# A change to a kernel

A Trainium2 kernel in raw Bass. Each change is traced through the code before it is run; then its result is given, and at the end why.

## The inputs

From the reference program:

~~~python
D_MODEL = 1024
BATCH = 1
SEQ = 256
DEPTH = 2
HEAD_DIM = 64
MEM_LEN = 256
MEM_HEADS = 4
MEM_WIDTH = MEM_HEADS * HEAD_DIM
MIX_WIDTH = D_MODEL
CONV_CH = MIX_WIDTH - MEM_WIDTH
CONV_WIDTH = 31
SWA_Q_HEADS = 12
SWA_KV_HEADS = 4
SWA_GROUP = SWA_Q_HEADS // SWA_KV_HEADS
SWA_Q_WIDTH = SWA_Q_HEADS * HEAD_DIM
SWA_KV_WIDTH = SWA_KV_HEADS * HEAD_DIM
WINDOW = 128
BLOCK = 128
D_FF_DENSE = 2816
N_EXPERTS = 8
TOP_K = 2
D_FF_EXPERT = 3584
N_EVEN = (DEPTH + 1) // 2
N_ODD = DEPTH // 2
RMS_EPS = 1e-6
LN_EPS = 1e-5
ALIBI_MAX_BIAS = 8.0
NEG_INF = -1e30
ROT_DIM = HEAD_DIM // 4
ROPE_THETA = 500000.0
DIL_GROUPS = ((128, 1), (512, 4), (2048, 16))
HEADS_PER_DIL_GROUP = 2
N_HEADS_A = len(DIL_GROUPS) * HEADS_PER_DIL_GROUP
N_HEADS_B = 6
N_HEADS_M = 4
MOBA_BLOCK = 256
MOBA_TOPK = 3
MOBA_Q_CHUNK = 32
N_MEM = 256
D_FF = 4 * D_MODEL
N_BRANCH = 3
WIDTH_A = N_HEADS_A * HEAD_DIM
WIDTH_A_OUT = HEADS_PER_DIL_GROUP * HEAD_DIM
WIDTH_B = N_HEADS_B * HEAD_DIM
def setup_inputs(seed=0):
    out = dict(first_inputs(seed))
    for name, value in second_inputs(seed + 1).items():
        if name != "x":
            out[name + "_2"] = value
    return out
def setup_inputs(seed=0):
    import zlib
    import numpy as np
    out = dict(_drawn_inputs(seed))
    spreads = {}
    factors = {'mem_norm_g': 4.192,
     'mem_k_norm_g': 8.0,
     'cv_memq_norm_g': 8.0,
     'sw_q_norm_g': 3.449,
     'sw_k_norm_g': 3.804,
     'sw_memq_norm_g': 8.0,
     'norm_mix_2': 3.961,
     'norm_mem_2': 8.0}
    for name, (base, spread) in spreads.items():
        noise = np.random.default_rng([zlib.crc32(name.encode()), seed]).standard_normal(out[name].shape)
        drawn = base * np.exp(spread * noise) if base else spread * noise
        out[name] = jnp.asarray(drawn.astype(out[name].dtype))
    for name, factor in factors.items():
        out[name] = (out[name] * factor).astype(out[name].dtype)
    return out
~~~

## The kernel

This version passes the check below. Parts that the changes do not touch are left out, as marked.

~~~python
import numpy as np
import concourse.bass as bass
from concourse import mybir
from contextlib import ExitStack
F32, F32R, I32 = mybir.dt.float32, mybir.dt.float32r, mybir.dt.int32
ACT, ALU, AX = mybir.ActivationFunctionType, mybir.AluOpType, mybir.AxisListType
P = 128
T = 2
S = T * P
D = 1024
KD = D // P
HD = 64
# ... lines 13 to 20 left out
NE, FFE = 8, 3584
KE = FFE // P
FF2 = 4096
TURN = 8
MAXJOB = 2 * TURN + 2
REALJOBS = NE + 3
SLOTS = 4
# ... lines 28 to 30 left out
LOOK = 3
QKV2 = 2560
TILES_SMX = 6
TILES = TILES_SMX + 4
BIG = 3.0e38
FULL = [2, 2, 2, 2]
PANELS_A = 3 * 4 + 2 + 4 + 8 + (FF1 // 256) * 4 + 2 * (FF1 // 256) + 12 + 8
PANELS_M = (FFE // 256) * 4 + 2 * (KE // 2)
PANELS_B = 4 + 11 * 4 + 6 + 8 + 8 * 4 + 2 * 16
EXTRA = 2
EXTRA_AT = 4 + 11 * 4 + 1
# ... lines 42 to 47 stand in the diff
SMALL = dict(mem_g=8, cvn=8, cvf=8, swn=8, swf=8, bglu=12, dww=FC * STEPS * QT, dwb=FC, lng=FC, lnb=FC,
             memk=1, cvq=1, swmq=1, swq=1, swk=1, sinks=12, router=KD * NE, norms2=48)
CONST = dict(ident=P, tri=P, ones=P, iota=P, slope=12, low=64,
             dist=2 * S, win=2 * S, dil4=2 * S, dil16=2 * S, causal=2 * S, cosx=T * 16, sinx=T * 16)
def columns(table):
    at, out = 0, {}
    for name, n in table.items():
        out[name] = (at, n)
        at += n
# ... lines 57 to 64 left out
def score_slots(plan):
    owner, out, done = [None] * TILES, [], 0
    for i, (at, n) in enumerate(plan):
# ... lines 68 to 76 left out
def steps_of(parts):
    return [(i, j, j == n - 1) for i, n in enumerate(parts) for j in range(n)]
# ... lines 79 to 83 left out
def build(nc, d):
    ctx = ExitStack()
    with ctx:
        cursor = [16512]
        def sb(name, shape, dt, at=None):
# ... lines 89 to 106 left out
        mhi = sb("mhi", [P, KE, P], F32R, region)
        mlo = sb("mlo", [P, KE, P], F32R, region + 14336)
# ... lines 109 to 122 left out
        mbuf = sb("mbuf", [P, T, D], F32)
# ... lines 124 to 139 left out
        x2hi = sb("x2hi", [P, KD, S], F32R, hn_at)
        x2lo = sb("x2lo", [P, KD, S], F32R, smx_at)
        shifted = [sb(f"shifted{c}", [P, QT, 2 * WIDE], F32, at) for c, at in enumerate(
            (region + 1024, region + 11264, region + 33536))]
        wst = [sb(f"wst{c}", [P, 2, STEPS, QT, QC], F32, at) for c, at in enumerate(
# ... lines 145 to 161 left out
        n2 = sb("n2", [P, 24], F32)
# ... lines 163 to 186 left out
        class Signals:
            def __init__(self, q):
# ... lines 189 to 192 left out
                self.used = sem(q + "used")
                self.free = sem(q + "free")
                self.tdone = sem(q + "tdone")
                self.thi = sem(q + "thi")
                self.tfree = sem(q + "tfree")
# ... lines 198 to 200 left out
                self.nhn = sem(q + "nhn")
# ... lines 202 to 224 left out
        A, B = Signals("a_"), Signals("b_")
# ... lines 226 to 265 left out
        s_chain = sem("s_chain")
# ... lines 267 to 276 left out
        s_picks = sem("s_picks")
# ... lines 278 to 286 left out
        s_res = sem("s_res")
        s_par = sem("s_par")
# ... lines 289 to 297 left out
        def home(w, p):
# ... lines 299 to 304 left out
            before = p - 1
# ... lines 306 to 313 left out
        class Walk:
# ... lines 315 to 326 left out
            def at(self, kind, plus=0):
                v = self.n[kind] + plus
                return v if self.it is None else self.it * self.per[kind] + v
            def loop(self, it, per):
                self.it, self.per, self.begin = it, per, dict(self.n)
            def after(self, turns):
                self.it, self.n = turns, dict(self.begin)
# ... lines 334 to 382 left out
        def _(e):
# ... lines 384 to 392 left out
            e.dma_start(mbuf[:, :, :], d["mem"].rearrange("(t p) n -> p t n", p=P)).then_inc(s_in[3], 16)
# ... lines 394 to 419 left out
            e.wait_ge(A.tdone, 8)
            e.dma_start(mbuf[:, :, :], d["mem2"].rearrange("(t p) n -> p t n", p=P)).then_inc(s_mem2, 16)
            e.wait_ge(s_masks, 16)
            for c in range(2):
                for j in range(TURN, REALJOBS):
                    e.dma_start(d[f"kept{c}"][j * P:(j + 1) * P, :], co("dist")).then_inc(s_fill, 16)
            rest = PANELS_A - first
            turns = rest // SLOTS
            with e.Fori(0, turns) as k:
                for i in range(SLOTS):
                    p = first + i
                    e.wait_ge(A.lo, k * SLOTS + (p + 1))
                    e.dma_start(raw[:, p % SLOTS, :], d["w1"][bass.ds(k * SLOTS + p, 1)].rearrange("a p n -> p (a n)")
                                ).then_inc(A.raw[p % SLOTS], 16)
            done = first + turns * SLOTS
            panels(A, lambda i: d["w1"][done + i], PANELS_A - done, done)
            hout = d["out"].rearrange("(t p) n -> p t n", p=P)
            def expert_panel(expert, panel, slot, split):
                e.wait_ge(A.lo, split)
                e.dma_start(deep[:, slot, :], d["wm"][bass.ds(expert * PANELS_M + panel, 1)].rearrange("a p n -> p (a n)")
                            ).then_inc(s_deep[slot], 16)
            for i in range(DEEP):
                expert_panel(0, i, i, PANELS_A + SLOTS)
            e.wait_ge(s_tab, 1)
            turns = e.value_load(tab[0:1, 0:1], min_val=1, max_val=2)
            split = PANELS_A + SLOTS + 1
            with e.Fori(0, turns) as it:
                for x in range(TURN):
                    expert = e.value_load(tab[0:1, bass.ds(it * TURN + (x + 1), 1)], min_val=0, max_val=NE)
                    for p in range(DEEP, PANELS_M):
                        expert_panel(expert, p, p % DEEP, it * (TURN * PANELS_M) + (x * PANELS_M + p - DEEP + split))
                    follower = e.value_load(tab[0:1, bass.ds(it * TURN + (x + 2), 1)], min_val=0, max_val=NE)
                    for i in range(DEEP):
                        expert_panel(follower, i, i, it * (TURN * PANELS_M) + ((x + 1) * PANELS_M - DEEP + split + i))
            def later_panel(i, panel, split):
                e.wait_ge(B.lo, split)
                e.dma_start(raw[:, i, :], d["wm"][bass.ds(panel, 1)].rearrange("a p n -> p (a n)")).then_inc(B.raw[i], 16)
# ... lines 457 to 464 left out
            e.wait_ge(B.zrdy, 2)
            e.dma_start(mbuf[:, 0, :], d["gfin"]).then_inc(s_gf, 16)
            for t in range(T):
                e.wait_ge(B.nhn, t + 1)
# ... lines 469 to 473 left out
        def _(e):
# ... lines 475 to 485 left out
            w = Walk(e, A)
# ... lines 487 to 515 left out
            R = scratch
# ... lines 517 to 529 left out
            def step(ins):
# ... lines 531 to 533 left out
            def summed(dst, src):
                for n in (4, 2):
                    step(e.tensor_tensor(src[..., 0:n], src[..., 0:n], src[..., n:2 * n], ALU.add))
                step(e.tensor_tensor(dst, src[..., 0], src[..., 1], ALU.add))
            e.wait_ge(s_who, 1)
            step(e.tensor_tensor(tmp, tmp, whose, ALU.mult))
            summed(off, tmp)
            step(e.tensor_scalar(off, off, float(P), 1000.0, ALU.mult, ALU.add))
            pos_t = pos.rearrange("p (t n) -> p t n", t=T)
            step(e.tensor_tensor(both, whose_t, pos_t.unsqueeze(2).to_broadcast(all_jobs), ALU.mult))
            summed(jobpos[:, :, :], both)
            step(e.tensor_tensor(jobpos[:, :, :], jobpos[:, :, :], off.unsqueeze(1).to_broadcast([P, T, MAXJOB]),
                                 ALU.subtract))
            e.sem_inc(s_jobs)
            step(e.tensor_scalar(top_one, rank, 0.5, 1.0, ALU.is_lt, ALU.mult))
            step(e.tensor_tensor(top_two, chosen, top_one, ALU.subtract))
            step(e.tensor_scalar(first, first, float(P), -1000.0, ALU.mult, ALU.add))
            place_t = place.rearrange("p (t n) -> p t n", t=T)
            step(e.tensor_tensor(place_t, pos_t, first.unsqueeze(1).to_broadcast([P, T, NE]), ALU.add))
            e.wait_ge(s_ra, 1)
            step(e.tensor_tensor(gate, gate, chosen, ALU.mult))
            for a, (mask_of, what) in enumerate(((top_one, place), (top_two, place), (top_one, gate), (top_two, gate))):
                step(e.tensor_tensor(picked[:, :, a, :], mask_of.rearrange("p (t n) -> p t n", t=T),
                                     what.rearrange("p (t n) -> p t n", t=T), ALU.mult))
            summed(picks[:, :, :], picked)
            total_t = total.rearrange("p (t a) -> p t a", a=1)
            step(e.tensor_tensor(total_t, picks[:, :, 2:3], picks[:, :, 3:4], ALU.add))
            step(e.tensor_tensor(total, total, halfneg[:, 0:1].to_broadcast([P, T]), ALU.pow))
            step(e.tensor_tensor(total, total, total, ALU.mult))
            step(e.tensor_tensor(picks[:, :, 2:4], picks[:, :, 2:4], total.unsqueeze(2).to_broadcast([P, T, 2]), ALU.mult))
            step(e.tensor_copy(rows_of[:, :, :], picks[:, :, 0:2]))
            e.sem_inc(s_picks)
# ... lines 566 to 571 stand in the diff
                e.wait_ge(s_picks, c + 2)
                for t in range(T):
                    for a in range(2):
                        e.indirect_dma_start(back[:, c, t, a, :], None, d[f"kept{c}"][0:REALJOBS * P, :],
                                             bass.IndirectOffsetOnAxis(ap=rows_of[:, t, a:a + 1], axis=0)
                                             ).then_inc(s_back[c], 16)
            w = Walk(e, B)
            for l in range(2):
# ... lines 580 to 594 left out
        def _(e):
            act = nc.scalar.activation
            def split_to(w, target):
                while w.split < target:
                    p = w.split
                    w.split += 1
                    slots, loaded, first = w.ring
                    depth = len(loaded)
                    slot, base = (p - first) % depth, 16 * ((p - first) // depth + 1)
                    if w.lead is not None and p < DEEP:
                        slots, slot = deep, p
                        e.wait_ge(s_deep[p], w.lead)
                    else:
                        e.wait_ge(loaded[slot], base if w.it is None else w.it * (16 * w.per["p"] // depth) + base)
                    hi, _, before = home(w, p)
                    q = before + SLOTS + 1
                    e.wait_ge(w.s.used, q if w.it is None else w.it * w.per["p"] + q)
                    act(hi, slots[:, slot, :], ACT.Copy).then_inc(w.s.hi, 1)
            def chunk(w, np_, last):
                w.n["p"] += np_
                split_to(w, min(w.n["p"] + LOOK, last))
                w.n["g"] += 1
            def complete(w):
                e.wait_ge(w.s.used, w.at("p", SLOTS))
# ... lines 619 to 627 left out
            def turned(w, gain, out=None):
                e.wait_ge(w.s.used, w.at("p", SLOTS))
                for q in range(4):
                    turned_group(w, q, gain, out)
            def turned_group(w, q, gain, out=None):
                e.wait_ge(w.s.tdone, w.at("t", 1))
                bank = TB[w.n["t"] % 2]
                for kk in range(2):
                    k = 2 * q + kk
                    i = act((xhi if out is None else out)[:, k, :], bank[:, kk * S:(kk + 1) * S], ACT.Copy,
                            scale=1.0 if gain is None else gain(k))
                i.then_inc(w.s.thi, 1)
                w.n["t"] += 1
            def turned_early(w, gain, out=None):
                for q in range(2):
                    split_to(w, min(w.n["p"] + 4 + q, last))
                    turned_group(w, q, gain, out)
            def turned_late(w, gain, out=None):
                for q in range(2, 4):
                    turned_group(w, q, gain, out)
# ... lines 648 to 654 left out
            def turned_heads(w, groups):
                for dst, n, scale in groups:
                    e.wait_ge(w.s.tdone, w.at("t", 1))
                    bank = TB[w.n["t"] % 2][:, 0:n * S].rearrange("p (a s) -> p a s", s=S)
                    act(dst[:, :, 0:P], bank[:, :, 0:P], ACT.Copy, scale=scale).then_inc(w.s.thi, 1)
# ... lines 660 to 779 left out
            e.wait_ge(w.s.used, w.at("p", SLOTS))
# ... lines 781 to 817 left out
            for q in range(2):
                turned_group(w, q, lambda k: sp("cvf", k, 1))
# ... lines 820 to 822 left out
            for c in range(FF1 // 256):
                chunk(w, 4, last)
# ... lines 825 to 829 left out
            split_to(w, w.n["p"] + LOOK + 1)
            e.wait_ge(s_frdy, FF1 // 256)
            squares(w, mbuf, (s_mem2, 16))
            chunk(w, FF1 // 256, last)
            turned_early(w, lambda k: sp("swn", k, 1))
            chunk(w, FF1 // 256, last)
# ... lines 836 to 845 left out
            chunk(w, 4, last)
            window_squares(0)
            chunk(w, 4, last)
# ... lines 849 to 852 left out
            chunk(w, 4, last)
# ... lines 854 to 874 left out
            chunk(w, 4, last)
            turned_early(w, lambda k: sp("swf", k, 1))
            chunk(w, 4, last)
            w.ring = (deep, s_deep, PANELS_A)
            split_to(w, w.n["p"] + 2)
            squares(w, h, (s_h, 6))
            for q in range(2, 4):
                turned_group(w, q, lambda k: sp("swf", k, 1))
# ... lines 883 to 886 left out
            split_to(w, w.n["p"] + LOOK)
# ... lines 888 to 896 left out
            def hidden_hi(c):
                e.wait_ge(w.s.tdone, w.at("t", 1))
                bank = TB[w.n["t"] % 2][:, :].rearrange("p (a s) -> p a s", s=P)
                act(mhi[:, 2 * c:2 * c + 4, :], bank, ACT.Copy).then_inc(w.s.thi, 1)
# ... lines 901 to 905 left out
            for c in range(2):
                e.drain().then_inc(s_kept[c], 16)
# ... lines 908 to 910 left out
            turns = e.value_load(tab[0:1, 0:1], min_val=1, max_val=2)
            with e.Fori(0, turns) as it:
                w.loop(it, PER_TURN)
                for x in range(TURN):
                    for c in range(FFE // 256):
                        chunk(w, 4, last)
                        complete(w)
                        g = w.n["g"] - 1
                        e.wait_ge(s_act, it * (TURN * 14) + (x * 14 + FF1 // 256 + max(c - 1, 0)))
                        act(sg[:, c % 2, 0:256], L[2 * (g % 2)][:, 0:256], ACT.Silu).then_inc(s_silu, 1)
                        if c >= 2 and c % 2 == 0:
                            hidden_hi(c - 2)
                    split_to(w, w.n["p"] + 6)
                    hidden_hi(FFE // 256 - 2)
                    if x % 2 == 0:
                        for half in range(2):
                            split_to(w, w.n["p"] + GATHER_AT + half * HALF_AT + SLOTS)
                            for q in (2 * half, 2 * half + 1):
# ... lines 929 to 935 stand in the diff
                        act(outf[:, c, :], L[2 * (g % 2)][:, :], ACT.Copy).then_inc(s_oh, 1)
                        e.wait_ge(s_oh, it * (TURN * 2) + (x * 2 + c + 1))
# ... lines 938 to 957 stand in the diff
                squares(w, h, (s_res, l * 4 + 0 + 4))
                for c in range(5):
                    chunk(w, 4, last)
                heads = [(mkT[:, :, :], 2, 1.0)] + [(qkT[:, a[0]:a[-1] + 1, :], len(a), 0.125 if kind == "q" else 1.0)
                                                   for a, kind in GROUPS2]
                p0, g0 = w.n["p"], w.n["g"]
                def gate_rows(c, bank, func):
                    e.wait_ge(w.s.used, p0 + 4 * (c + 1) + SLOTS)
# ... lines 966 to 1045 left out
                for q in range(2):
                    turned_group(w, q, None)
                split_to(w, q0 + 12)
                for q in range(2, 4):
                    turned_group(w, q, None)
                split_to(w, q0 + 16)
                for q in range(2):
                    turned_group(w, q, lambda k: n2[:, 16 + k:17 + k], x2hi)
# ... lines 1054 to 1056 left out
                turned_late(w, lambda k: n2[:, 16 + k:17 + k], x2hi)
                squares(w, h, (s_res, l * 4 + 2 + 4))
                for c in range(8):
                    chunk(w, 4, last)
# ... lines 1061 to 1074 left out
                for c in range(2):
                    if l == 0 and c == 1:
                        e.wait_ge(s_par, 2)
                        for q, step in enumerate(MEM_AT):
                            split_to(w, w.n["p"] + step + LOOK)
                            turned_group(w, q, lambda k: n2[:, k:k + 1], x2hi)
                    chunk(w, 16, last)
            e.wait_ge(s_res, 11)
# ... lines 1083 to 1093 left out
        def _(e):
            v = nc.vector
            def split_to(w, target):
                while w.split < target:
                    p = w.split
                    w.split += 1
                    q = p + 1
                    slots, loaded, first = w.ring
                    slot = (p - first) % len(loaded)
                    if w.lead is not None and p < DEEP:
                        slots, slot = deep, p
                    e.wait_ge(w.s.hi, q if w.it is None else w.it * w.per["p"] + q)
                    hi, lo, _ = home(w, p)
                    v.tensor_tensor(lo, slots[:, slot, :], hi.bitcast(F32), ALU.subtract).then_inc(w.s.lo, 1)
            def chunk(w, np_, last):
                w.n["p"] += np_
                split_to(w, min(w.n["p"] + LOOK, last))
                e.wait_ge(w.s.used, w.at("p", SLOTS))
                e.wait_ge(w.s.free, w.at("g", 2))
                w.n["g"] += 1
                return L[2 * ((w.n["g"] - 1) % 2)], L[2 * ((w.n["g"] - 1) % 2) + 1]
            def settled(w, np_):
                w.n["p"] += np_
                e.wait_ge(w.s.used, w.at("p", SLOTS))
# ... lines 1118 to 1124 left out
            def scaled_rows(w, dst, src):
# ... lines 1126 to 1129 left out
                i.then_inc(w.s.nhn, 1)
# ... lines 1131 to 1136 left out
            def turned_group(w, q, gain, out=None):
                hi, lo = (xhi, xlo) if out is None else out
                e.wait_ge(w.s.thi, w.at("t", 1))
                bank = TB[w.n["t"] % 2]
                for kk in range(2):
                    k = 2 * q + kk
                    i = v.scalar_tensor_tensor(lo[:, k, :], bank[:, kk * S:(kk + 1) * S],
                                               1.0 if gain is None else gain(k), hi[:, k, :].bitcast(F32),
                                               ALU.mult, ALU.subtract)
                i.then_inc(w.s.tfree, 1)
                w.n["t"] += 1
# ... lines 1148 to 1174 left out
            def turned_heads(w, groups):
                for dst, n, scale in groups:
                    e.wait_ge(w.s.thi, w.at("t", 1))
                    bank = TB[w.n["t"] % 2][:, 0:n * S].rearrange("p (a s) -> p a s", s=S)
                    v.tensor_scalar(dst[:, :, P:S], bank[:, :, P:S], scale, None, ALU.mult).then_inc(w.s.tfree, 1)
# ... lines 1180 to 1299 left out
            e.drain().then_inc(A.lo, SLOTS)
            e.drain().then_inc(A.free, 2)
            e.drain().then_inc(A.tfree, 2)
            e.drain().then_inc(A.sfree, 4)
            e.drain().then_inc(A.ofree, 2)
# ... lines 1305 to 1334 left out
            def glu(c, banks):
# ... lines 1336 to 1338 left out
                e.sem_inc(A.free)
# ... lines 1340 to 1370 left out
            e.sem_inc(A.free)
# ... lines 1372 to 1408 left out
            e.sem_inc(A.free)
# ... lines 1410 to 1449 left out
            for c in range(FF1 // 256):
# ... lines 1451 to 1457 left out
                e.sem_inc(A.free)
# ... lines 1459 to 1474 left out
            def evicted(c, banks):
# ... lines 1476 to 1480 left out
                e.sem_inc(A.free)
# ... lines 1482 to 1527 left out
            add_rows(w, chunk(w, 4, last), 0, s_h)
            turned_early(w, lambda k: sp("swf", k, 1))
            add_rows(w, chunk(w, 4, last), 1, s_h)
            w.ring = (deep, s_deep, PANELS_A)
            split_to(w, w.n["p"] + 2)
            mean_square(w)
            for q in range(2, 4):
                turned_group(w, q, lambda k: sp("swf", k, 1))
            def gains(l):
                v.tensor_copy(n2[:, :], small[:, bass.ds(l * 24 + SM["norms2"][0], 24)]).then_inc(s_par, 1)
                e.wait_ge(s_par, l + 1)
# ... lines 1539 to 1542 left out
            R = scratch
# ... lines 1544 to 1579 left out
            before = R[:, 384:448].rearrange("p (a b) -> p a b", b=NE)
            w.link(v.tensor_tensor(before, nj.unsqueeze(1).to_broadcast([P, NE, NE]), low, ALU.mult))
            w.link(v.reduce_sum(first, before, axis=AX.X))
# ... lines 1583 to 1588 left out
            v.tensor_scalar(R[:, 1063:1064], end[:, NE - 1:NE], TURN + 0.5, 1.0, ALU.is_gt, ALU.add)
# ... lines 1590 to 1602 left out
            turns = e.value_load(tab[0:1, 0:1], min_val=1, max_val=2)
# ... lines 1604 to 1620 left out
            def hidden_lo(c):
                e.wait_ge(w.s.thi, w.at("t", 1))
                bank = TB[w.n["t"] % 2][:, :].rearrange("p (a s) -> p a s", s=P)
                v.tensor_tensor(mlo[:, 2 * c:2 * c + 4, :], bank, mhi[:, 2 * c:2 * c + 4, :].bitcast(F32), ALU.subtract
                                ).then_inc(w.s.tfree, 1)
                w.n["t"] += 1
            def add_kept(w, c):
                e.wait_ge(s_back[c], 16 * 2 * T)
                for a in range(2):
                    for t in range(T):
                        x = h[:, t, c * 512:(c + 1) * 512]
                        i = v.scalar_tensor_tensor(x, back[:, c, t, a, :], picks[:, t, 2 + a:3 + a], x, ALU.mult, ALU.add)
                    w.link(i)
# ... lines 1634 to 1637 left out
            split_to(w, w.n["p"] + LOOK)
            with e.Fori(0, turns) as it:
                w.loop(it, PER_TURN)
                for x in range(TURN):
                    for c in range(FFE // 256):
                        banks = chunk(w, 4, last)
                        e.wait_ge(s_silu, it * (TURN * 14) + (x * 14 + FF1 // 256 + c + 1))
                        y = sg[:, c % 2, 0:256]
                        v.tensor_tensor(hn[:, c // 2 % 2, c % 2 * 256:c % 2 * 256 + 256], y, banks[0][:, 256:512], ALU.mult).then_inc(s_act, 1)
                        e.wait_ge(s_act, it * (TURN * 14) + (x * 14 + FF1 // 256 + c + 1))
# ... lines 1648 to 1650 left out
                        if c == 11 and x % 2 == 0:
                            e.wait_ge(s_jobs, 1)
                            select(jobpos[:, :, bass.ds(it * TURN + (x + 1), 2)])
                    split_to(w, w.n["p"] + 6)
                    hidden_lo(FFE // 256 - 2)
                    if x % 2 == 0:
                        for half in range(2):
                            split_to(w, w.n["p"] + GATHER_AT + half * HALF_AT + SLOTS)
                            for q in (2 * half, 2 * half + 1):
# ... lines 1660 to 1665 stand in the diff
                w.end(("p", "g", "t", "vd"))
            w.after(turns)
            e.drain().then_inc(B.lo, SLOTS + LOOK)
            w = Walk(e, B, B.vd).led(turns)
            w.split = LOOK
            for l in range(2):
                w.layer(l)
                last = 2 * PANELS_B
# ... lines 1674 to 1685 stand in the diff
                    e.drain().then_inc(s_res, 1)
                banks = chunk(w, 4, last)
                for t in range(T):
                    w.link(v.tensor_copy(mkv[:, t, :], banks[t][:, :]))
                e.sem_inc(B.free)
                e.sem_inc(s_z2)
                turned_late(w, lambda k: n2[:, 8 + k:9 + k])
                mean_square(w)
                for c in range(5):
                    if c < 5:
                        banks = chunk(w, 4, last)
# ... lines 1697 to 1701 left out
                        e.sem_inc(B.free)
                        if c == 4:
# ... lines 1704 to 1715 left out
                            e.sem_inc(B.zrdy)
# ... lines 1717 to 1796 left out
                def second_branch(n):
                    e.wait_ge(w.s.used, q0 + 3 * n + 2 + SLOTS)
                    gated(n, 1, L[2 * (g1 % 2):2 * (g1 % 2) + T], w.s.free)
                def third_branch(n):
                    e.wait_ge(w.s.used, q0 + 3 * n + 3 + SLOTS)
# ... lines 1802 to 1820 left out
                for q in range(2):
                    turned_group(w, q, None)
# ... lines 1823 to 1826 left out
                for q in range(2, 4):
                    turned_group(w, q, None)
# ... lines 1829 to 1839 left out
                for c in range(8):
                    banks = chunk(w, 4, last)
                    for b in range(2):
                        n = 2 * c + b
                        e.wait_ge(s_r2, l * 16 + n + 1)
                        if b == 1:
                            e.sem_inc(B.free)
# ... lines 1847 to 1854 left out
                for c in range(2):
# ... lines 1856 to 1871 left out
                    e.sem_inc(s_res)
# ... lines 1873 to 1880 left out
            for t in range(T):
# ... lines 1882 to 1886 left out
                else:
                    e.wait_ge(w.s.used, w.at("p", SLOTS))
# ... lines 1889 to 1892 left out
                v.tensor_tensor(hn[:, t, 512:D], x, mbuf[:, 0, 512:D], ALU.mult).then_inc(s_endv, 1)
# ... lines 1894 to 1896 left out
                v.tensor_scalar(hn[:, t, 0:640], hn[:, t, 0:640], mean, None, ALU.mult).then_inc(B.nhn, 1)
        @block.tensor
        def _(e):
            mm, tr = nc.tensor.matmul, nc.tensor.transpose
            def chunk_tokens(w, lhi, llo, panels, ntok=T, width=512, k0=0, before=None, pitch=512, at=0):
                e.wait_ge(w.s.free, w.at("g", 1))
                g, k, n = w.n["g"], k0, sum(panels)
                for step, tiles in enumerate(panels):
                    if before is not None:
                        before(step)
                    e.wait_ge(w.s.lo, w.at("p", 1 + SLOTS))
                    phi, plo, _ = home(w, w.n["p"])
                    for kk in range(tiles):
                        cols = slice(kk * pitch, kk * pitch + width)
                        for t in range(ntok):
                            row = slice((at + t) * P, (at + t + 1) * P)
                            for q, (x, y) in enumerate(((lhi, phi), (lhi, plo), (llo, phi))):
                                i = mm(L[2 * (g % 2) + t][:, 0:width], x[:, k, row], y[:, cols],
                                       start=(k == k0 and q == 0), stop=(k == k0 + n - 1 and q == 2))
                        k += 1
                    i.then_inc(w.s.used, 1)
                    w.n["p"] += 1
                w.n["g"] += 1
            def chunk_rows(w, lhi, llo, n, done):
# ... lines 1921 to 1930 left out
                for step in range(first):
                    e.wait_ge(w.s.lo, w.at("p", 1 + SLOTS))
                    panel(step, 0)
                    panel(step, 1).then_inc(w.s.used, 1)
                    w.n["p"] += 1
                for t in range(T):
                    for step in range(first, n):
                        e.wait_ge(w.s.lo, w.at("p", 1 + SLOTS))
                        i = panel(step, t)
                        if t == 1:
                            i.then_inc(w.s.used, 1)
# ... lines 1942 to 1946 left out
            def chunk_features(w, before=None, hi=xhi, lo=xlo):
                e.wait_ge(w.s.free, w.at("g", 1))
                g = w.n["g"]
                for j in range(4):
# ... lines 1951 to 1962 left out
                    i.then_inc(w.s.used, 1)
# ... lines 1964 to 1968 left out
            def turn(w, tiles):
                e.wait_ge(w.s.tfree, w.at("t", 1))
                for c, src in tiles:
                    i = tr(TB[w.n["t"] % 2][:, c:c + P], src, ident)
                i.then_inc(w.s.tdone, 1)
                w.n["t"] += 1
            def turn_group(w, src, q):
                turn(w, [(kk * S + t * P, src[:, t, (2 * q + kk) * P:(2 * q + kk + 1) * P])
                         for kk in range(2) for t in range(T)])
            def turn_rows(w, src, ready):
# ... lines 1979 to 1981 left out
                def before(panel):
                    if panel == 1:
                        turn_group(w, src, 3)
                    e.wait_ge(w.s.tfree, w.at("t", max(panel - 1, 0)))
                return before
            def early(w, src, ready):
                def before(panel):
# ... lines 1989 to 1992 left out
            def late(w, src, ready):
                def before(panel):
                    if panel == 0:
                        e.wait_ge(w.s.tfree, w.at("t", 1))
# ... lines 1997 to 2000 left out
                    if panel >= 2:
                        e.wait_ge(w.s.tfree, w.at("t", panel - 1))
# ... lines 2003 to 2010 left out
            def turn_heads(w, groups):
                e.wait_ge(w.s.tfree, w.at("t", 2))
# ... lines 2013 to 2115 left out
            e.drain().then_inc(A.used, SLOTS)
            e.drain().then_inc(A.rcopy, 2)
            e.drain().then_inc(A.pv, 2)
# ... lines 2119 to 2141 left out
            def first_rows(panel):
# ... lines 2143 to 2146 left out
                e.wait_ge(w.s.tfree, w.at("t", max(panel - 1, 0)))
# ... lines 2148 to 2163 left out
            e.wait_ge(A.zrdy, 1)
            turn(w, [(c * S + t * P, z[:, t, c * P:(c + 1) * P]) for c in range(2) for t in range(T)])
            memory = mem_pairs(0)
            def layer_norm(panel):
# ... lines 2168 to 2182 left out
                elif panel == 3:
                    e.wait_ge(w.s.tfree, w.at("t", 1))
                    spread_factors(SC[0], 0, (s_dg, 2))
            chunk_tokens(w, xhi, xlo, FULL, before=layer_norm)
            def out_half(c, j, kk, ahead=0):
# ... lines 2188 to 2195 left out
                if kk == 1:
                    i.then_inc(w.s.used, 1)
# ... lines 2198 to 2201 left out
            for j in range(3):
                e.wait_ge(s_llo, j + 1)
                out_panel(0, j)
                if j == 1:
                    e.wait_ge(A.zrdy, 2)
                    turn(w, [(c * S + t * P, mkv[:, t, c * P:(c + 1) * P]) for c in range(2) for t in range(T)])
            e.wait_ge(w.s.tfree, w.at("t", 2))
# ... lines 2209 to 2239 left out
            chunk_tokens(w, fhi, flo, [2] * (FF1 // 256), before=lambda i: e.wait_ge(s_frdy, i + 1))
            chunk_tokens(w, fhi, flo, [2] * (FF1 // 256), before=early(w, h, (s_h, 3)))
            rows = late(w, h, (s_h, 4))
            chunk_tokens(w, xhi, xlo, FULL, before=rows)
            chunk_tokens(w, xhi, xlo, FULL)
# ... lines 2245 to 2256 left out
            def first_scores(panel):
                if panel == 2:
                    e.wait_ge(w.s.tfree, w.at("t", 2))
                    e.wait_ge(A.zrdy, 3)
# ... lines 2261 to 2268 left out
            chunk_tokens(w, xhi, xlo, FULL, before=first_scores)
            e.wait_ge(A.zrdy, 4)
            window_head(2)
            window_head(3)
            for i in range(10):
                if i == 3:
                    e.wait_ge(A.zrdy, 5)
# ... lines 2276 to 2297 left out
            chunk_tokens(w, chi, clo, FULL, before=lambda i: placed(2 * i + 1))
            chunk_tokens(w, chi, clo, FULL, before=early(w, h, (s_h, 5)))
# ... lines 2300 to 2308 left out
            e.wait_ge(w.s.tfree, w.at("t", 2))
# ... lines 2310 to 2312 left out
            for q in range(2, 4):
                turn_group(w, h, q)
            warm(7, idle)
            e.wait_ge(w.s.tfree, w.at("t", 2))
# ... lines 2317 to 2333 left out
            def gather_first():
                e.wait_ge(s_sel, 1)
                for k in range(KD):
                    out = SC[k // 4][:, (k % 4) * P:(k % 4 + 1) * P]
                    for t in range(T):
                        for q, x in enumerate((tokhi, toklo)):
# ... lines 2340 to 2343 left out
            def gather_pair(quarter):
                for a in range(2):
                    k = 2 * quarter + a
                    for t in range(T):
                        for q, x in enumerate((tokhi, toklo)):
# ... lines 2349 to 2354 left out
            turns = e.value_load(tab[0:1, 0:1], min_val=1, max_val=2)
            with e.Fori(0, turns) as it:
                w.loop(it, PER_TURN)
                for x in range(TURN):
                    def gathered(panel):
                        e.wait_ge(s_xj, it * (TURN * 2) + (4 * ((x + 1) // 2) + panel + 1))
                    def turn_hidden(c):
                        e.wait_ge(s_act, it * (TURN * 14) + (x * 14 + FF1 // 256 + c + 1))
                        turn(w, [(kk * P, hn[:, c // 2 % 2, kk * P:(kk + 1) * P]) for kk in range(4)])
                    for c in range(FFE // 256):
                        chunk_tokens(w, xhi, xlo, FULL, ntok=1, before=gathered if c == 0 else None, at=1 - x % 2)
                        if c >= 2 and c % 2 == 0:
                            turn_hidden(c - 1)
                    def hidden_ready(i):
                        if i == 0:
                            e.wait_ge(w.s.tfree, w.at("t", 1))
                        if i == 3:
                            turn_hidden(FFE // 256 - 1)
                        if x % 2 == 0 and i == GATHER_AT:
                            e.wait_ge(s_sel, it * (TURN // 2) + (x // 2 + 2))
                            gather_pair(0)
                            gather_pair(1)
                        if x % 2 == 0 and i == GATHER_AT + HALF_AT:
                            for quarter in (2, 3):
                                e.wait_ge(s_xj, it * (TURN * 2) + (x * 2 + quarter + 3))
                                gather_pair(quarter)
                        if i == 10:
                            e.wait_ge(w.s.tfree, w.at("t", 1))
# ... lines 2383 to 2398 stand in the diff
                if l == 1:
                    w.layer(l)
                ahead = early(w, h, (s_res, l * 4 + 3))
                def entry(panel):
                    if l == 1:
                        if panel == 0:
# ... lines 2405 to 2415 stand in the diff
                for c in range(5):
                    chunk_tokens(w, xhi, xlo, FULL, before=rows if c == 0 else None)
                heads = [[(c * S + t * P, mkv[:, t, c * P:(c + 1) * P]) for c in range(2) for t in range(T)]] + [
                    [(c * S + t * P, z[:, t, PAIRS2[a]:PAIRS2[a] + P]) for c, a in enumerate(pairs) for t in range(T)]
                    for pairs, _ in GROUPS2]
                def parted(q, vcol):
                    return (q, qkT[:, q + 3, :], lambda x, kt: z[:, kt, vcol + x * HD:vcol + (x + 1) * HD])
                g0 = w.n["g"]
# ... lines 2424 to 2428 left out
                def gate(bank, step):
                    e.wait_ge(w.s.lo, w.at("p", 1 + SLOTS))
                    phi, plo, _ = home(w, w.n["p"])
                    for kk in range(2):
                        k = 2 * step + kk
                        for t in range(T):
                            for q, (x, y) in enumerate(((xhi, phi), (xhi, plo), (xlo, phi))):
# ... lines 2436 to 2438 left out
                    i.then_inc(w.s.used, 1)
# ... lines 2440 to 2444 left out
                e.wait_ge(w.s.tfree, w.at("t", 2))
                e.wait_ge(B.zrdy, l + 1)
# ... lines 2447 to 2462 left out
                e.wait_ge(B.hact, (l + 1) * 5)
                e.wait_ge(B.hdve, (l + 1) * 5)
# ... lines 2465 to 2519 left out
                def products(banks, lhi, llo, k, cols, start, stop):
                    phi, plo, _ = home(w, w.n["p"])
                    for t in range(T):
                        for q, (x, y) in enumerate(((lhi, phi), (lhi, plo), (llo, phi))):
# ... lines 2524 to 2526 left out
                def used(i):
                    i.then_inc(w.s.used, 1)
# ... lines 2529 to 2531 left out
                for n in range(2):
# ... lines 2533 to 2538 left out
                    used(products(banks, chi, clo, 1, far, True, False))
                    e.wait_ge(w.s.lo, w.at("p", 1 + SLOTS))
                    products(banks, chi, clo, 2, near, False, False)
                    used(products(banks, chi, clo, 3, far, False, True))
                    w.n["g"] += 1
                    if n == 1:
                        e.wait_ge(s_y2, 2 * l + 1)
                        for q in range(2):
                            turn_group(w, hn, q)
                    chunk_tokens(w, chi, clo, [2], k0=4)
                def out_panel(c, j):
# ... lines 2550 to 2552 left out
                    used(products(banks, xhi, xlo, 2 * j + 1, far, False, j == 3))
                e.wait_ge(w.s.free, w.at("g", 1))
                e.wait_ge(w.s.tfree, w.at("t", 1))
                out_panel(0, 0)
                e.wait_ge(w.s.tfree, w.at("t", 2))
# ... lines 2558 to 2564 left out
                e.wait_ge(w.s.tfree, w.at("t", 1))
                out_panel(0, 2)
                e.wait_ge(w.s.tfree, w.at("t", 2))
                out_panel(0, 3)
                out_panel(1, 2)
                e.wait_ge(s_res, l * 4 + 5)
# ... lines 2571 to 2674 left out
~~~

## The check

Each version is built for the chip and then run in the instruction-level simulator with its race detector on. The run must end, and the outputs must be finite and agree with the reference within bounds. A version can fail by a data race, a semaphore race, a deadlock, NaN or inf, wrong values, a read of memory that it has not written, or a refusal by the build. The simulator fills memory that was never written with NaN and refuses most reads of bytes that still belong to an earlier tile.

## Change 1, to the kernel above

~~~diff
--- before.py
+++ after.py
@@ -42,6 +42,7 @@
 PER_JOB = dict(p=PANELS_M, g=16, t=7, n=0, h=0, s=0, a=0, r=0, v=0, o=0, u=0, k=0, va=0, vd=2)
 PER_TURN = {k: TURN * v for k, v in PER_JOB.items()}
 PER_TURN["vd"] = TURN // 2
+PER_TURN["t"] = TURN * PER_JOB["t"] + 4
 W2 = NE * PANELS_M
 MEM_AT = (4, 6, 8, 10)
 PER_LAYER = dict(p=PANELS_B, g=28, t=20, n=2, h=0, s=16, a=6, r=16, v=8, o=6, u=6, k=10, va=0)
@@ -566,6 +567,7 @@
             e.wait_ge(s_tab, 1)
             turns = e.value_load(tab[0:1, 0:1], min_val=1, max_val=2)
             e.wait_ge(s_fill, 16 * 2 * (REALJOBS - TURN))
+            e.wait_ge(A.used, turns * PER_TURN["p"] + (PANELS_A + SLOTS - 4))
             for c in range(2):
                 e.wait_ge(s_kept[c], turns * (16 * TURN) + 16)
                 e.sem_inc(s_picks)
@@ -929,7 +931,15 @@
                                 e.wait_ge(s_gat, it * (TURN * 2) + (x * 2 + q + 3))
                                 pair_hi(q)
                     for c in range(2):
-                        chunk(w, KE // 2, last)
+                        closing = x == TURN - 1 and c == 1
+                        if closing:
+                            e.wait_ge(s_par, 1)
+                            for q, step in enumerate(MEM_AT):
+                                split_to(w, w.n["p"] + step + LOOK)
+                                turned_group(w, q, lambda k: n2[:, k:k + 1], x2hi)
+                        w.n["p"] += KE // 2
+                        split_to(w, w.n["p"] + (1 if closing else LOOK))
+                        w.n["g"] += 1
                         complete(w)
                         g = w.n["g"] - 1
                         e.wait_ge(s_kept[c], it * (16 * TURN) + 16 * (x + 1))
@@ -938,20 +948,19 @@
                         e.dma_start(d[f"kept{c}"][bass.ds(it * (TURN * P) + x * P, P), :], outf[:, c, :]
                                     ).then_inc(s_kept[c], 16)
                         e.sem_inc(w.s.free)
+                        split_to(w, w.n["p"] + LOOK)
                 w.end("pgt")
             w.after(turns)
             w = Walk(e, B, B.va).led(turns)
             w.split = LOOK
             e.drain().then_inc(B.hi, LOOK)
             e.drain().then_inc(B.free, 2)
+            e.drain().then_inc(B.thi, 4)
             for l in range(2):
                 w.layer(l)
                 last = 2 * PANELS_B
                 if l == 0:
-                    e.wait_ge(s_par, 1)
-                    e.wait_ge(w.s.used, w.at("p", SLOTS))
-                    for q in range(4):
-                        turned_group(w, q, lambda k: n2[:, k:k + 1], x2hi)
+                    w.n["t"] += 4
                 turned_early(w, lambda k: n2[:, 8 + k:9 + k])
                 chunk(w, 4, last)
                 turned_late(w, lambda k: n2[:, 8 + k:9 + k])
@@ -1660,6 +1669,10 @@
                                 e.wait_ge(s_xhi, it * (TURN * 2) + (x * 2 + q + 5))
                                 pair_lo(q)
                     for c in range(2):
+                        if x == TURN - 1 and c == 1:
+                            for q, step in enumerate(MEM_AT):
+                                split_to(w, w.n["p"] + step + LOOK)
+                                turned_group(w, q, lambda k: n2[:, k:k + 1], (x2hi, x2lo))
                         w.n["p"] += KE // 2
                         split_to(w, w.n["p"] + LOOK)
                         w.n["g"] += 1
@@ -1674,12 +1687,10 @@
                 if l == 0:
                     e.drain().then_inc(B.sfree, 4)
                     e.drain().then_inc(B.ofree, 2)
+                    w.n["t"] += 4
                     e.wait_ge(s_picks, 1)
-                    for q in range(4):
-                        turned_group(w, q, lambda k: n2[:, k:k + 1], (x2hi, x2lo))
-                        if q == 1:
-                            add_kept(w, 0)
-                            e.drain().then_inc(s_res, 3)
+                    add_kept(w, 0)
+                    e.drain().then_inc(s_res, 3)
                 turned_early(w, lambda k: n2[:, 8 + k:9 + k])
                 if l == 0:
                     add_kept(w, 1)
@@ -2383,16 +2394,21 @@
                         if i == 12:
                             e.wait_ge(w.s.tfree, w.at("t", 2))
                     chunk_tokens(w, mhi, mlo, [2] * (KE // 2), ntok=1, before=hidden_ready)
-                    chunk_tokens(w, mhi, mlo, [2] * (KE // 2), ntok=1)
+                    def memory_rows(i):
+                        if i == MEM_AT[0]:
+                            e.wait_ge(A.nhn, 1)
+                        if i in MEM_AT:
+                            turn_group(w, mbuf, MEM_AT.index(i))
+                    chunk_tokens(w, mhi, mlo, [2] * (KE // 2), ntok=1, before=memory_rows if x == TURN - 1 else None)
                 w.end("pgt")
+            w.after(turns)
+            e.wait_ge(A.tfree, w.at("t", 2))
             e.drain().then_inc(B.used, SLOTS)
-            e.drain().then_inc(B.tfree, 2)
+            e.drain().then_inc(B.tfree, 6)
+            e.drain().then_inc(B.tdone, 4)
             w = Walk(e, B)
             w.layer(0)
-            e.wait_ge(A.nhn, 1)
-            turn_group(w, mbuf, 0)
-            turn_group(w, mbuf, 1)
-            turn_group(w, mbuf, 2)
+            w.n["t"] += 4
             e.drain().then_inc(B.rcopy, 2)
             e.drain().then_inc(B.pv, 2)
             for l in range(2):
@@ -2405,11 +2421,6 @@
                             e.wait_ge(w.s.tfree, w.at("t", 2))
                         ahead(panel)
                         return
-                    if panel == 1:
-                        turn_group(w, mbuf, 3)
-                    e.wait_ge(w.s.tfree, w.at("t", max(panel - 1, 0)))
-                    if panel == 3:
-                        e.wait_ge(w.s.tfree, w.at("t", 1))
                     ahead(panel)
                 chunk_tokens(w, x2hi, x2lo, FULL, before=entry)
                 rows = late(w, h, (s_res, l * 4 + 4))
~~~

### Trace

1. Hunks in order.
- `PER_TURN["t"]` rises from 56 to 60.
- The gpsimd queue gains a wait on `A.used` before the `kept` gathers into `back`.
- Scalar, closing chunk (`x == 7`, `c == 1`): waits `s_par`, makes four `turned_group` writes to `x2hi` from `TB`, and splits to +1 now and to +3 after the output.
- Scalar, after the loop: seeds `B.thi` by 4, drops its memory turns and bumps `t` by 4.
- Vector, closing chunk: four writes of `x2lo`. After the loop it bumps `t` by 4 and keeps `add_kept(w, 0)` with `s_res`.
- Tensor: `memory_rows` transposes `mbuf` before panels 4, 6, 8 and 10. After the loop it waits on `A.tfree`, seeds `B.tfree` 6 and `B.tdone` 4, and bumps `t`.
- Tensor `entry`: the fourth transpose and its `tfree` waits go.

2. Turn counts in the loop. Per job the tensor issues `turn_hidden` at c = 2, 4, ..., 12, which is six, plus one at `i == 3`: seven. Eight jobs give 56, and `memory_rows` adds 4 when x is 7, making 60. Scalar and vector each add four `turned_group` calls in the same job. So `w.end` sees 60 on all three. Since 60 is even, `TB[w.n["t"] % 2]` picks the same bank at run time as at trace time in a second turn.

3. Does the tensor hang in the closing chunk? Let P0 be its first panel. Before panel 4 it has issued panels P0..P0+3, then turns q0. Scalar and vector run `split_to(P0+7)`, reaching panel P0+6. The reuse distance sits in the omitted lines of `home`. If it is three slots, P0+6 needs P0+3 used, which holds before panel 4; a larger distance is easier.
- q1 at panel 6: the split reaches P0+8, which needs P0+5.
- q2 at panel 8: `wait_ge(w.s.tfree, w.at("t", 1))` needs q0 freed. Vector frees it after the split to P0+7, before q1.
- q3 at panel 10: the split reaches P0+12, which needs P0+9.
- Afterwards scalar splits to P0+15, covering panels 13 and 14, before `complete`.
All 14 panels can be consumed. Each tensor turn precedes its panel and depends only on earlier ones, so no cycle forms.

4. Vector then asks for `split_to(P0+17)` while scalar stops at P0+15. Scalar continues through `complete`, `s_kept`, the copy to `outf`, its DMA and `sem_inc(w.s.free)`, then splits to +3. None of the printed waits there is raised by vector after its pending split, so vector is released. The tensor's next turn needs `w.s.free`, which scalar raises before that last split.

5. Refill of `deep` for the follower: `expert_panel(follower, i, i, ...)` waits `A.lo` at (x+1)*84 - DEEP + split + i. Vector has made `lo` through P0+13 before the first follower panel, so panel 0 of the follower can load before scalar needs it at P0+14.

6. Could `s_par` deadlock inside the loop? Scalar now waits for `gains(0)` within it. The vector code between loop and layer 0 is fully printed and has no `gains` call. The old post-loop wait `s_par, 1` preceded vector's printed `turned_group`, so the call lies in the omitted text before the loop. Likewise `A.nhn` is raised by `scaled_rows` with the A walk, which ends right after the loop. The omitted lines inside the loop are few, and the old post-loop wait also needed it, so it should lie before the loop; its line is not printed.

7. `x2hi` lies at `hn_at`, over `hn`, 8 x 256 x 4 = 8192 bytes each. The last read of `hn` in job 7 is `turn_hidden(13)` at `i == 3` of the previous chunk. Scalar writes `x2hi` after `tdone` of q0, a later transpose on the same queue, and TensorE matmuls complete in program order as the Trainium skill's TensorE page states. In a second turn vector rewrites `hn` at c = 0, after its own `thi` waits and its own reads of `x2hi`. The memory turns then repeat in that turn from unchanged `mbuf`, so the final values are right. No printed write touches `mbuf` in the loop.

8. `x2lo` lies at `smx_at`. The old order was `e.wait_ge(s_picks, 1)` first, then the writes. Now the writes come before that wait. Does gpsimd still read there? Its `scratch` chain runs to `e.sem_inc(s_picks)`, and vector's loop only waits `s_jobs`, which covers the first part. If `scratch`, or a live expert operand such as `mhi`, overlaps `smx_at`, this is an unordered write. The allocations are omitted, so no overlap is shown. `add_kept` reads `picks` itself and gives the wait another purpose. This remains the largest open risk.

9. Semaphores at the handover. Tensor waits `A.tfree` at `w.at("t", 2)` after `w.after(turns)`. With a seed of 2 that means every A turn, q3 of the memory included, has been freed. It therefore orders every `x2hi` and `x2lo` write before `chunk_tokens(w, x2hi, x2lo, ...)`, replacing the waits dropped from `entry`. B begins at t = 4:
- tensor needs `B.tfree` 5 for turn 4 and 6 for turn 5, and the seed is 6;
- scalar needs `B.tdone` 5 against a seed of 4;
- vector needs `B.thi` 5 against a seed of 4.
The next real turn supplies each missing unit. Each seed is ordered ahead of later increments: vector cannot raise `B.tfree` before `B.thi` 5, which follows `B.tdone` 5, which follows tensor's seeds. The `TB` banks are free, so restarting at bank 0 is safe.

10. The first B chunk. Panels 0 to 2 have `lo` from `SLOTS + LOOK`. Vector does `add_kept(w, 0)`, raises `s_res` by 3, and enters `turned_early`. Tensor's `early(w, h, (s_res, 3))` is met by that. `add_kept` waits `s_back[0]`, set by gpsimd after `s_kept[0]`, and nothing there needs B progress. Scalar drops its wait on `used`, but its write of `xhi` in `turned_early` follows `B.tdone` 5, which tensor posts after all expert matmuls.

11. The gpsimd wait: `turns * 672 + PANELS_A + SLOTS - 4` is four panels short of the final `A.used`. It is reached when P0+9 is consumed, and no tensor step depends on gpsimd there. It only delays the gathers, and the `s_kept` waits for data remain. The `turns` expression has the form used on the next wait.

12. Operands: the ACT copy reads PSUM with an `n2` scale from SBUF. Vector's `scalar_tensor_tensor` has one PSUM tensor and one SBUF tensor, within the one-PSUM-input rule on the PSUM page. Destinations are the ones used before.

13. Weighing: counts, seeds and interleaving agree. The riskiest new access is the `x2lo` write before `s_picks`. Its use by the tensor is closed by `e.wait_ge(A.tfree, w.at("t", 2))`, while its aliasing rests on unseen allocations. The forecast is a pass, with a data race as the main alternative.

Verdict before the run: it passes the check (chance of passing: 66 in 100).

### Result

The version failed with a data race.

~~~text
RaceCondition: Single-core race (core 0)
WRITE(x2lo_89) without proper synchronization with prior op READ(SMX_77) which is Pool instruction #49, but this WRITE is only synchronized with Pool instructions through #48.
Prior Instruction I-7368 :  PL TensorScalarPtr out=[dt.float32@SMX_77_set+1088:[[3072, 128], [1, 16]]] in=[dt.float32@SMX_77_set+24:[[3072, 128], [1, 16]], 0.5, 1] op0=AluOpType.is_lt reverse0=False op1=AluOpType.mult reverse1=False apply_transpose=False is_tensor_scalar_addr=False is_scalar_tensor_tensor=False is_tensor_tensor_scan=False negate_second_output=False  update:S[s_chain]++1
Current Instruction I-19175 : DVE TensorScalarPtr wait:S[a_thi]>=R[DVE_tmp_19172] out=[dt.float32r@x2lo_89_set:[[2048, 128], [1, 256]]] in=[dt.float32@TB0_set:[[512, 128], [1, 256]], dt.float32@n2_102_set:[[24, 128], [1, 1]], dt.float32@x2hi_88_set:[[2048, 128], [1, 256]]] op0=AluOpType.mult reverse0=False op1=AluOpType.subtract reverse1=False apply_transpose=False is_tensor_scalar_addr=False is_scalar_tensor_tensor=True is_tensor_tensor_scan=False negate_second_output=False 
~~~

## Trying a fix

Step 8 found this. The race is DVE I-19175 writing `x2lo_89` against Pool I-7368 reading `SMX_77` for `top_one`, after `s_jobs`. Vector must wait for the end of the Pool chain, `s_picks` at 1, before its closing-chunk writes; the wait after the loop comes too late.

~~~diff
--- before.py
+++ after.py
@@ -1671,4 +1671,5 @@
                     for c in range(2):
                         if x == TURN - 1 and c == 1:
+                            e.wait_ge(s_picks, 1)
                             for q, step in enumerate(MEM_AT):
                                 split_to(w, w.n["p"] + step + LOOK)
~~~

The first `s_picks` increment follows every scratch step on Pool and precedes its waits on `A.used` and `s_kept`, so the new wait closes no printed cycle. Later increments follow the counted one on the same queue, so repeating the wait in a second turn is safe. The remaining risks are a second alias of `smx_at`, such as a token operand, or another hazard that this race hid. A pass is likelier. Chance of passing: 80 in 100.

The patched version passed the check.

The run confirms that waiting for the end of Pool's chain closes the reported race and that no second fault shows in the check; the patched version was not run on a chip. The patch cures the fault and keeps the change. It gives up only that vector's closing chunk may run ahead of Pool's routing chain. The `e.wait_ge(s_picks, 1)` after the loop now orders nothing new. The token operand named in the forecast was a guess at left-out allocations. The body of `step`, which decides whether the first `s_picks` increment comes after the last chained instruction has finished, is left out too; that the order holds rests on the passing run.

## Why change 1 failed

The deciding rule is that engines run independently and only semaphores order them, as the Trainium skill's architecture overview states; a write into aliased bytes needs the other engine's last access behind a wait. Before the change, `e.wait_ge(s_picks, 1)` stood ahead of all four vector `turned_group` calls.

A chip is exposed too. A late Pool could read overwritten routing values or write into `x2lo`. The long gap of expert work makes this unlikely, but nothing forbids it (not run).

The trace in hindsight. Step 8 found the place and then let it go. It said that `add_kept` "gives the wait another purpose". That was not checked.

`add_kept` begins with `e.wait_ge(s_back[c], 16 * 2 * T)`, and Pool starts those gathers only after `e.wait_ge(s_picks, c + 2)`. The picks are thus already ordered for it. The printed code showed before the run that `add_kept` did not need the wait at level 1, which pointed to the writes right behind it, into `x2lo` at `smx_at`. That Pool's scratch overlaps `smx_at` was not printed, and the message supplied it.

Step 13 rightly said that the `A.tfree` wait closes the tensor's use of `x2lo`, and that the aliasing was open. That wait orders a later reader and does nothing for Pool's earlier accesses, so the forecast of a pass rested on the point that step 8 had let go. The patched version supplies that order inside the loop.

The counts in steps 2, 3, 5, 9 and 11 hold on recount.

To carry over. When writes into an aliased buffer are moved ahead of a wait that stays behind, ask what that wait protects. If the code left after it is already ordered by another semaphore, the wait most likely guarded the moved writes.
